# A change to a kernel

A Trainium2 kernel in Tile for eight cores. Each change is traced through the code before it is run; then its result is given, and at the end why.

## The inputs

From the reference program:

~~~python
D_MODEL = 1024
BATCH = 1
SEQ = 1024
DEPTH = 2
CTX_LEN = 256
GRID_W = 64
ROPE_BASE = 10000.0
NORM_EPS = 1e-6
NEG_INF = -1e30
A_HEADS = 8
A_KV_HEADS = 2
A_HEAD_DIM = 64
A_WIDTH = A_HEADS * A_HEAD_DIM
A_KV_WIDTH = A_KV_HEADS * A_HEAD_DIM
WINDOW = 128
A_BLOCK = 128
B_GROUPS = 8
B_WIDTH = D_MODEL // 2
B_GROUP_DIM = B_WIDTH // B_GROUPS
CHUNK = 128
EVEN_MIX = A_WIDTH + B_WIDTH
EVEN_SPLITS = [A_WIDTH, A_WIDTH + A_KV_WIDTH, A_WIDTH + 2 * A_KV_WIDTH,
               A_WIDTH + 2 * A_KV_WIDTH + B_WIDTH, A_WIDTH + 2 * A_KV_WIDTH + 2 * B_WIDTH]
EVEN_IN = A_WIDTH + 2 * A_KV_WIDTH + 2 * B_WIDTH + EVEN_MIX
C_HEADS = 16
C_NOPE = 64
C_ROPE = 32
C_V = 64
Q_RANK = 256
KV_RANK = 128
C_WIDTH = C_HEADS * C_V
ODD_SPLITS = [Q_RANK, Q_RANK + KV_RANK, Q_RANK + KV_RANK + C_ROPE]
ODD_IN = Q_RANK + KV_RANK + C_ROPE + C_WIDTH
Q_BLOCK = 128
N_EVEN = (DEPTH + 1) // 2
N_ODD = DEPTH // 2
kernel_name = 'hybrid_dit_window_gmlp_mla'
_drawn_inputs = setup_float32
def setup_float32(seed: int = 0) -> dict:
    key = jax.random.key(0)
    ks = jax.random.split(key, 24)
    f32 = jnp.float32
    def nrm(k, shape, s=1.0):
        return jax.random.normal(k, shape, f32) * s
    def w(k, shape, fan_in, g=1.0):
        return nrm(k, shape, g * fan_in ** -0.5)
    def gain(k, shape):
        return 1.0 + nrm(k, shape, 0.05)
    return {
        'x': nrm(ks[0], (BATCH, SEQ, D_MODEL)),
        'c': nrm(ks[1], (BATCH, D_MODEL)),
        'ctx': nrm(ks[2], (BATCH, CTX_LEN, D_MODEL)),
        'c_ctx': nrm(ks[3], (D_MODEL,)),
        'norm_g': gain(ks[4], (DEPTH, D_MODEL)),
        'w_ada': w(ks[5], (DEPTH, D_MODEL, 3 * D_MODEL), D_MODEL, 0.5),
        'b_ada': nrm(ks[6], (DEPTH, 3 * D_MODEL), 0.02),
        'w_in0': w(ks[7], (N_EVEN, D_MODEL, EVEN_IN), D_MODEL),
        'sink0': nrm(ks[8], (N_EVEN, A_HEADS), 0.5),
        'gm_ln_g': gain(ks[9], (N_EVEN, B_WIDTH)),
        'gm_ln_b': nrm(ks[10], (N_EVEN, B_WIDTH), 0.02),
        'gm_ws': w(ks[11], (N_EVEN, B_GROUPS, CHUNK, CHUNK), CHUNK),
        'gm_bs': 1.0 + nrm(ks[12], (N_EVEN, B_GROUPS, CHUNK), 0.02),
        'w_out0': w(ks[13], (N_EVEN, EVEN_MIX, D_MODEL), EVEN_MIX),
        'w_in1': w(ks[14], (N_ODD, D_MODEL, ODD_IN), D_MODEL),
        'q_norm': gain(ks[15], (N_ODD, Q_RANK)),
        'w_qb': w(ks[16], (N_ODD, Q_RANK, C_HEADS * (C_NOPE + C_ROPE)), Q_RANK),
        'kv_norm': gain(ks[17], (N_ODD, KV_RANK)),
        'w_kvb': w(ks[18], (N_ODD, KV_RANK, C_HEADS * (C_NOPE + C_V)), KV_RANK),
        'w_out1': w(ks[19], (N_ODD, C_WIDTH, D_MODEL), C_WIDTH),
        'final_g': gain(ks[20], (D_MODEL,)),
    }
def setup_float32(seed=0):
    import zlib
    import numpy as np
    out = dict(_drawn_inputs(seed))
    spreads = {}
    factors = {'ctx': 6.076,
     'norm_g': 4.853,
     'b_ada': 4.366,
     'sink0': 8.0,
     'gm_ln_g': 8.0,
     'gm_ln_b': 8.0,
     'gm_bs': 8.0,
     'q_norm': 8.0,
     'w_qb': 3.225,
     'kv_norm': 8.0}
    for name, (base, spread) in spreads.items():
        noise = np.random.default_rng([zlib.crc32(name.encode()), seed]).standard_normal(out[name].shape)
        drawn = base * np.exp(spread * noise) if base else spread * noise
        out[name] = __import__('jax').numpy.asarray(drawn.astype(out[name].dtype))
    for name, factor in factors.items():
        out[name] = (out[name] * factor).astype(out[name].dtype)
    return out
def setup_inputs():
    return {k: jnp.asarray(v).astype(jnp.bfloat16) for k, v in setup_float32(0).items()}
~~~

## The kernel

This version passes the check below. Parts that the changes do not touch are left out, as marked.

~~~python
from contextlib import ExitStack
import numpy as np
import ml_dtypes
from concourse import mybir
import concourse.bass as bass
F32, F16, BF = mybir.dt.float32, mybir.dt.float16, mybir.dt.bfloat16
ACTF = mybir.ActivationFunctionType
ALU = mybir.AluOpType
AX = mybir.AxisListType
G8 = [list(range(8))]
ALL = ("core_a", "core_b", "hbm")
EPS = 1e-6
# ... lines 13 to 31 stand in the diff
def input_shard_spec():
    return {
        "x": (None, ALL, None),
        "ctx": (None, ALL, None),
        "w_ada": (None, None, ALL),
        "b_ada": (None, ALL),
        "w_qb": (None, None, ALL),
        "w_kvb": (None, None, ALL),
    }
def _rope_tables(pos_row, pos_col, d):
    half = d // 2
    inv = 10000.0 ** (-np.arange(half // 2, dtype=np.float32) / (half // 2))
    ar = pos_row[:, None].astype(np.float32) * inv[None]
    ac = pos_col[:, None].astype(np.float32) * inv[None]
    ang = np.concatenate([ar, ar, ac, ac], 1)
    return np.cos(ang).T, np.sin(ang).T
def _rot(d):
    half = d // 2
    q = half // 2
    r = np.zeros((d, d), np.float32)
# ... lines 52 to 56 left out
def _tables():
    n = 1024
    row, col = np.arange(n) // 64, np.arange(n) % 64
    c64, s64 = _rope_tables(row, col, 64)
    c32, s32 = _rope_tables(row, col, 32)
    cs = np.zeros((8, 128, 256), np.float32)
    kp = np.zeros((8, 64, 128), np.float32)
    mk = np.zeros((8, 128, 512), np.float32)
    i = np.arange(128)
    ii = np.zeros((128, 384), np.float16)
    ii[:, 0:128] = np.eye(128)
    ii[0:64, 128:192] = _rot(64)
    ii[64:128, 192:256] = _rot(64)
    ii[:, 256:384] = np.eye(128).astype(ml_dtypes.bfloat16).view(np.float16)
    sel = np.zeros((128, 2, 64), np.float16)
    for h in range(2):
        for j in range(32):
            sel[32 * h + j, h, 32 * h + j] = 1.0
            sel[64 + 32 * h + j, h, 32 * h + j] = 1.0
    for p in range(8):
        sl = slice(p * 128, p * 128 + 128)
        for g in (0, 64):
            cs[p, g : g + 64, 0:128] = c64[:, sl]
            cs[p, g : g + 64, 128:256] = s64[:, sl]
        kp[p, 0:32] = c32[:, sl]
        kp[p, 32:64] = s32[:, sl]
        prev = np.where(i[None, :] >= i[:, None], 0.0, -1e30)
        nxt = np.where(i[None, :] <= i[:, None], 0.0, -1e30)
        if p == 0:
            prev[:] = -1e30
        if p == 7:
            nxt[:] = -1e30
        mk[p, :, 0:128] = prev
        mk[p, :, 128:256] = nxt
        mk[p, :, 256:384] = prev.T
        mk[p, :, 384:512] = nxt.T
# ... lines 93 to 99 stand in the diff
    mm = T.matmul
    act = S.activation
    tid, tsel, tcs, tkp, tmk, tq1 = (nc.inline_tensor(t, name=f"tab{i}") for i, t in enumerate(_tables()))
    x, ctx = ins["x"], ins["ctx"]
    with tc.sbuf_pool(name="sb", bufs=1) as sb, ExitStack() as es_late, ExitStack() as es_early:
        cur = [es_early.enter_context(tc.sbuf_pool(name="ea", bufs=1))]
        wk = es_early.enter_context(tc.sbuf_pool(name="wke", bufs=2))
        es_ps = ExitStack()
        ps = es_ps.enter_context(tc.psum_pool(name="ps", bufs=3))
        def t1(shape, dt, name):
            return (sb if name in BASE else cur[0]).tile(shape, dt, name=name)
        def pt(tag, shape=(128, 512), dt=F32):
            return ps.tile(list(shape), dt, name="p_" + tag, tag=tag, bufs={"s": 3, "st": 3, "o": 2}[tag])
        ET = mybir.EngineType
        es_man = ExitStack()
        es_man.enter_context(tc.manual_schedule(engines={ET.PE, ET.DVE, ET.Activation, ET.Pool, ET.SP}))
        if True:
# ... lines 117 to 119 left out
            P.dma_start(out=cc[0:8, :], in_=ins["c"][0, :].rearrange("(a b) -> a b", b=128))
            P.dma_start(out=cc[8:16, :], in_=ins["c_ctx"][:].rearrange("(a b) -> a b", b=128))
# ... lines 122 to 127 left out
            D.dma_start(out=xt[:], in_=x[0])
            S.dma_start(out=tid_s[:], in_=tid[:])
            D.dma_start(out=xo[:], in_=ctx[0])
            D.dma_start(out=wada[0][:], in_=ins["w_ada"][0].rearrange("(k p) n -> p k n", p=128))
            S.dma_start(out=cb[0:6, :], in_=ins["b_ada"][:, :].rearrange("l (a b) -> (l a) b", b=128))
            S.dma_start(out=cb[6:22, :], in_=ins["norm_g"][:, :].rearrange("l (a b) -> (l a) b", b=128))
            S.preload_act_table_set("gelu_and_others")
            ident, rot64, identb = tid_s[:, 0:128], tid_s[:, 128:256], tid_s[:, 256:384].bitcast(BF)
            W0 = ins["w_in0"][0].rearrange("(k p) n -> p k n", p=128)
            W = ins["w_out0"][0].rearrange("(i p) n -> p i n", p=128)
            W1 = ins["w_in1"][0].rearrange("(k p) n -> p k n", p=128)
# ... lines 139 to 145 left out
            D.dma_start(out=wkv[:], in_=W0[:, :, 512:768])
            P.dma_start(out=cb2[0:2, :], in_=ins["q_norm"][:, :].rearrange("l (a b) -> (l a) b", b=128))
            P.dma_start(out=cb2[2:3, :], in_=ins["kv_norm"][:, :])
            pid = D.partition_id()
            cs0 = t1([128, 256], F16, "cs0")
            D.dma_start(out=cs0[:], in_=tcs[bass.ds(pid, 1), :, :].rearrange("a p f -> (a p) f"))
            wsn = t1([128, 8, 128], BF, "wsn")
            half = t1([128, 8], F32, "half")
            P.memset(half[:], -0.5)
            eps_t = t1([128, 1], F32, "eps_t")
# ... lines 156 to 163 stand in the diff
            held.append(D.dma_start(out=tmk_s[:], in_=tmk[bass.ds(pid, 1), :, :].rearrange("a p f -> (a p) f")))
            wsc = t1([32, 8, 128], BF, "wsc")
            held.append(D.dma_start(out=wsc[:], in_=ins["gm_ws"][0, :, bass.ds((pid % 4) * 32, 32), :].rearrange("g p q -> p g q")))
            sinkB = t1([128, 8], BF, "sinkB")
            sinkC = t1([128, 2], BF, "sinkC")
            lnG = t1([128, 512], BF, "lnG")
            lnB = t1([128, 512], BF, "lnB")
            held.append(D.dma_start(out=lnG[:], in_=ins["gm_ln_g"][0].partition_broadcast(128)))
            held.append(D.dma_start(out=wsn[:], in_=ins["gm_ws"][0].rearrange("g p q -> p g q")))
            held_b.append(D.dma_start(out=wvv[:], in_=W0[:, :, 1280:1792]))
# ... lines 174 to 181 stand in the diff
            D.dma_start(out=w1[:, :, 0:416], in_=W1[:, :, 0:416])
            D.dma_start(out=wo0[:, :, 512:1024], in_=W[:, :, 512:1024])
            tkp_s = t1([128, 128], F16, "tkp_s")
            D.dma_start(out=tkp_s[64:128, :], in_=tkp[bass.ds(pid, 1), :, :].rearrange("a p f -> (a p) f"))
            wqb = t1([128, 2, 192], BF, "wqb")
            D.dma_start(out=wqb[:], in_=ins["w_qb"][0].rearrange("(k p) n -> p k n", p=128))
            wkvb = t1([128, 256], BF, "wkvb")
            D.dma_start(out=wkvb[:], in_=ins["w_kvb"][0])
            D.dma_start(out=w1[:, :, 416:1440], in_=W1[:, :, 416:1440])
            sel = t1([128, 2, 64], F16, "sel")
            D.dma_start(out=sel[:], in_=tsel[:])
            cs1 = t1([128, 1024], F16, "cs1")
            D.dma_start(out=cs1[:], in_=tq1[:])
        def after(insts, dep, why):
            for i in insts:
                tc.add_manual_dep(i.ins, dep.ins.name, mybir.DependencyInfo(mybir.DependencyClass.Sync, mybir.DependencyReason.DATA), reason=why)
        def order(b, a):
            tc.add_manual_dep(b.ins, a.ins.name, mybir.DependencyInfo(mybir.DependencyClass.NoSync, mybir.DependencyReason.DATA), reason="order")
        qA = [t1([128, 4, 128], F16, f"qA{g}") for g in range(2)]
# ... lines 201 to 203 left out
        for q_ in (qA, qC, kW, kC):
            V.memset(q_[0][64:128], 0.0)
            V.memset(q_[1][0:64], 0.0)
        for k_ in (kW, kC):
            V.memset(k_[0][64:65], 1.0)
            V.memset(k_[1][0:1], 1.0)
# ... lines 210 to 227 left out
        def x_rs(i):
            r = xts[i][1]
            P.tensor_tensor(out=rsd[0:r, i : i + 1], in0=ssq[0:r, i : i + 1], in1=half[0:r, 0:1], op=ALU.pow)
# ... lines 231 to 233 left out
        def x_tr(i):
            r = xts[i][1]
            px = pt("st", (128, 8, r), F16)
            for k in range(8):
                T.transpose(px[:, k, :], xns[i][0:r, 128 * k : 128 * k + 128], ident[0:r, 0:r])
            V.tensor_copy(hT[:, :, 128 * i : 128 * i + r], px[:])
        def x_raw(i):
            t, r = xts[i]
            pr = pt("s", (128, 8, r), BF)
            for k in range(8):
                T.transpose(pr[:, k, :], t[0:r, 128 * k : 128 * k + 128], identb[0:r, 0:r])
            S.copy(xT[:, :, 128 * i : 128 * i + r], pr[:])
        pcc = pt("o", (128, 16), BF)
        T.transpose(pcc[:], cc[:], identb[0:16, 0:16])
# ... lines 248 to 254 left out
        V.scalar_tensor_tensor(out=cond[:], in0=th[:], scalar=1.0, in1=cT[:], op0=ALU.add, op1=ALU.mult)
# ... lines 256 to 258 left out
        T.transpose(pcb[:, 16:38], cb[0:22, :], identb[0:22, 0:22])
# ... lines 260 to 267 left out
        def ada_out(l, pm):
            m = t1([128, 6], F32, f"m{l}")
            bias = cbT[:, 16 + 3 * l : 19 + 3 * l].unsqueeze(2).to_broadcast([128, 3, 2])
# ... lines 271 to 289 left out
        after(held, m0i, "exchange goes first")
        x_rs(1)
        P.dma_start(out=sinkB[:], in_=ins["sink0"][0].partition_broadcast(128))
# ... lines 293 to 300 left out
        A0, B0, G0 = ada_cols(0)
        V.tensor_tensor(out=hT[:, :, 128:160], in0=hT[:, :, 128:160], in1=A0[:, :, 1:2].to_broadcast([128, 8, 32]), op=ALU.mult)
        V.tensor_tensor(out=hT[:, :, 128:160], in0=hT[:, :, 128:160], in1=B0[:, :, 1:2].to_broadcast([128, 8, 32]), op=ALU.add)
        for k in range(8):
            if k in (3, 4, 5):
                act(hT[:, k, 0:128], hT[:, k, 0:128], ACTF.Identity, scale=A0[:, k, 0:1], bias=B0[:, k, 0:1])
            else:
                (V if k < 2 else P).tensor_scalar(out=hT[:, k, 0:128], in0=hT[:, k, 0:128], scalar1=A0[:, k, 0:1], scalar2=B0[:, k, 0:1], op0=ALU.mult, op1=ALU.add)
# ... lines 309 to 318 left out
        for k in range(8):
            mm(pv0[:], wkv[:, k, 128:256], hT[:, k, :], start=(k == 0), stop=(k == 7))
        pkr = pt("s", (128, 128))
        mm(pkr[:], rot64, kraw[:], start=True, stop=True)
        S.copy(kvx[:, 1, :], pv0[:])
        kt1 = t1([128, 128], F16, "kt1")
        kt2 = t1([128, 128], F16, "kt2")
        V.tensor_tensor(out=kt1[:], in0=kraw[:], in1=cs0[:, 0:128], op=ALU.mult)
        V.tensor_tensor(out=kt2[:], in0=pkr[:], in1=cs0[:, 128:256], op=ALU.mult)
        kvi = V.tensor_tensor(out=kvx[:, 0, 0:128], in0=kt1[:], in1=kt2[:], op=ALU.add)
        gather([(kv_all[:].rearrange("p r a f -> p r (a f)"), kvx[:].rearrange("p a f -> p (a f)"))])
        after(held_b, kvi, "exchange goes first")
        lv = {}
        vsel = t1([128, 4, 128], F16, "vsel")
        qs = t1([128, 4, 160], F16, "qs")
        qt1 = t1([128, 4, 128], F16, "qt1")
        qt2 = t1([128, 4, 128], F16, "qt2")
        mxs = t1([128, 8, 2], F32, "mxs")
        mxc = t1([128, 2], F32, "mxc")
        mx8 = t1([128, 8], F32, "mx8")
        nm = t1([128, 10], F16, "nm")
        es = t1([128, 10], F32, "es")
        gv = [t1([128, 512], F16, f"gv{j}") for j in range(2)]
        vvc = t1([128, 4, 32], F16, "vvc")
# ... lines 343 to 347 left out
        wsT = t1([128, 8, 128], BF, "wsT")
        wsT2 = t1([128, 8, 32], BF, "wsT2")
        cat = t1([128, 8, 160], F16, "cat")
        aR = t1([128, 8, 64], F16, "aR")
        acR = t1([128, 2, 2, 64], F16, "acR")
        den = t1([128, 10], F32, "den")
        rin = t1([128, 10], F32, "rin")
        pat = t1([128, 4, 128], F16, "pat")
        pac = t1([128, 4, 2, 32], F16, "pac")
        vvs = t1([128, 4, 4, 32], F16, "vvs")
# ... lines 358 to 363 stand in the diff
        wins = [bass.ds((pidv + 7) % 8, 1), bass.ds((pidv + 1) % 8, 1)]
        def o_O(n, d):
            lv["O", n] = py = pt("st", (128, 160))
            out_proj(py, n, range(4))
        def out_proj(py, n, ks):
            for k in ks:
# ... lines 370 to 383 stand in the diff
            for g in range(2):
                S.copy(kW[g][rows[g], 256:384], kvx[rows[g], 0, 0:128])
        def o_KS(a, d):
            for j, sl in enumerate(wins):
                for g in range(2):
                    V.tensor_copy(kW[g][rows[g], 128 * j : 128 * j + 128], kv_all[rows[g], sl, 0, 0:128].rearrange("p a f -> p (a f)"))
        def o_VS(a, d):
            for j, sl in enumerate(wins):
                V.tensor_copy(vsel[:, j, :], kv_all[:, sl, 1, 0:128].rearrange("p a f -> p (a f)"))
        def o_KC(a, d):
            for g in range(2):
                S.copy(kC[g][rows[g], :].rearrange("p (r f) -> p r f", f=32), kv_all[rows[g], :, 0, 128:160])
        def o_VC(a, d):
            S.copy(vsel[:, 2:4, :].rearrange("p a f -> p (a f)").rearrange("p (r f) -> p r f", f=32), kv_all[:, :, 1, 128:160])
        def o_Q(hf, d):
            lv["Q", hf] = pq = pt("o", (128, 2, 160))
            for i in range(2):
                for k in range(8):
                    for g in range(2):
                        c = 256 * g + 64 * (2 * hf + i)
                        mm(pq[rows[g], i, :], wq[:, k, c : c + 64], hT[:, k, :], start=(k == 0), stop=(k == 7), tile_position=(0, 64 * g), skip_group_check=True)
        def o_QS(hf, d):
            S.mul(qs[:, 2 * hf : 2 * hf + 2, :], lv["Q", hf][:], 0.125)
# ... lines 407 to 409 left out
        def o_QX(hf, d):
            h2 = slice(2 * hf, 2 * hf + 2)
            V.tensor_tensor(out=qt1[:, h2, :], in0=qs[:, h2, 0:128], in1=cs0[:, 0:128].unsqueeze(1).to_broadcast([128, 2, 128]), op=ALU.mult)
        def o_QY(hf, d):
            h2 = slice(2 * hf, 2 * hf + 2)
            V.tensor_tensor(out=qt2[:, h2, :], in0=lv["QR", hf][:], in1=cs0[:, 128:256].unsqueeze(1).to_broadcast([128, 2, 128]), op=ALU.mult)
        def o_QA(hf, d):
            h2 = slice(2 * hf, 2 * hf + 2)
            for g in range(2):
                V.tensor_tensor(out=qA[g][rows[g], h2, :], in0=qt1[rows[g], h2], in1=qt2[rows[g], h2], op=ALU.add)
        def o_QC(hf, d):
            h2 = slice(2 * hf, 2 * hf + 2)
            for g in range(2):
                S.copy(qC[g][rows[g], h2, :], qs[rows[g], h2, 128:160])
        def o_SC(a, d):
            lv["SC"] = psc = pt("o", (128, 2, 256))
            for g in range(2):
                mm(psc[:, g, :], qC[g][:].rearrange("p i q -> p (i q)"), kC[g][:], start=True, stop=True)
        def o_RC(a, d):
            V.tensor_reduce(out=mxc[:], in_=lv["SC"][:], axis=AX.X, op=ALU.max)
        def o_S(h, d):
            g, i = h // 4, h % 4
            lv["S", h] = pa = pt("s")
            mm(pa[:, 0:384], qA[g][:, i, :], kW[g][:], start=True, stop=False, skip_group_check=True)
            mm(pa[:, 0:256], identb, tmk_s[:, 0:256], start=False, stop=True, skip_group_check=True)
            mm(pa[:, 384:512], qA[g][:, i, :], kC[g][:, 0:128], start=True, stop=True, skip_group_check=True)
        def o_R(h, d):
            V.tensor_reduce(out=mxs[:, h, 0:1], in_=lv["S", h][:], axis=AX.X, op=ALU.max)
        def o_SB(g, d):
            lv["SB", g] = pb = pt("st", (128, 4, 128))
            for i in range(4):
                mm(pb[:, i, :], qA[g][:, i, :], kC[g][:, 128:256], start=True, stop=True)
# ... lines 442 to 454 left out
        def o_NP(g, d):
            lv["NP", g] = pm_ = pt("s")
            for i in range(4):
                mm(pm_[:, 128 * i : 128 * i + 128], nm[:, 4 * g + i : 4 * g + i + 1].to_broadcast([128, 128]), ident, start=True, stop=True)
        def o_NQ(g, d):
            r = one_rows[g]
            S.copy(qA[g][r : r + 1, :, :], lv["NP", g][r : r + 1, :].rearrange("p (i q) -> p i q", i=4))
        def o_NC(g, d):
            lv["NC", g] = pt("o", (128, 128))
            mm(lv["NC", g][:], nm[:, 8 + g : 9 + g].to_broadcast([128, 128]), ident, start=True, stop=True)
# ... lines 465 to 467 left out
        def o_VT(a, d):
            if a == 0:
                lv["VT0"] = pvt = pt("st", (128, 4, 128), F16)
                for j in range(4):
                    T.transpose(pvt[:, j, :], vsel[:, j, :], ident)
            else:
                lv["VT1"] = pvo = pt("st", (128, 128), F16)
                T.transpose(pvo[:], kvx[:, 1, 0:128], ident)
        def o_VA(a, d):
            if a == 0:
                pvt = lv["VT0"]
                S.copy(vx[:, 0:2, :, 0:64], pvt[:, 0:2].rearrange("p b (g c) -> p b g c", g=2))
                S.copy(vx[:, 3:5, :, 0:64], pvt[:, 2:4].rearrange("p b (g c) -> p b g c", g=2))
            else:
                S.copy(vx[:, 2, :, 0:64], lv["VT1"][:].rearrange("p (g c) -> p g c", g=2))
        def o_VVC(a, d):
            lv["VVC"] = pvc = pt("o", (128, 4, 32))
# ... lines 485 to 487 left out
        def o_GVC(a, d):
            lv["GVC"] = act(vvc[:], lv["VVC"][:], ACTF.Gelu)
        def o_AD(a, d):
            lv["AD"] = pt("o", (128, 6))
            ada_mm(1, lv["AD"])
        def o_AM(a, d):
            lv["m1"], lv["AM"] = ada_out(1, lv["AD"])
        def o_XV(a, d):
            gather([(vvc_all[:].rearrange("p r a f -> p r (a f)"), vvc[:].rearrange("p a f -> p (a f)")), (M[1][:], lv["m1"][:])])
            for i_ in ("GVC", "AM"):
                after(held_c, lv[i_], "exchange goes first")
        def o_VV(a, d):
            lv["VV"] = pvv = pt("st")
            for k in range(8):
                mm(pvv[:], hT[:, k, 0:128], wvv[:, k, :], start=(k == 0), stop=(k == 7))
        def o_GVV(a, d):
            act(gv[0][:], lv["VV"][:], ACTF.Gelu)
# ... lines 505 to 507 left out
                for k in range(8):
                    c = 128 * (2 * a + i)
                    mm(pu[:, i, :], wu[:, k, c : c + 128], hT[:, k, :], start=(k == 0), stop=(k == 7))
        def o_GU(a, d):
            act(ug[:, 2 * a : 2 * a + 2, :], lv["U", a][:], ACTF.Gelu)
        def o_PL(a, d):
            S.preload_act_table_set("exp_and_others")
        def o_ES(a, d):
            act(es[:], es[:], ACTF.Exp)
# ... lines 517 to 528 stand in the diff
                mm(pc[:, kb, :], kC[g][:, 128 * kb : 128 * kb + 128], qC[g][:], start=True, stop=True)
        def o_EC(g, d):
            lv["EC", g] = ec = wk.tile([128, 2, 128], F16, name="pe0c")
            act(ec[:], lv["TC", g][:], ACTF.Exp)
        def o_AV(g, d):
            lv["AV", g] = po = pt("o", (128, 4, 65))
            for i in range(4):
                for kb in range(5):
                    mm(po[:, i, :], lv["E", g, kb][:, 128 * i : 128 * i + 128], vx[:, kb, g, :], start=(kb == 0), stop=(kb == 4))
        def o_AN(g, d):
# ... lines 539 to 541 left out
            V.tensor_tensor(out=aR[:, c, :], in0=po[:, :, 0:64], in1=rin[:, c].unsqueeze(2).to_broadcast([128, 4, 64]), op=ALU.mult)
        def o_AC(g, d):
            lv["AC", g] = poc = pt("o", (128, 65))
            for kb in range(2):
                mm(poc[:], lv["EC", g][:, kb, :], vx[:, 3 + kb, g, :], start=(kb == 0), stop=(kb == 1))
# ... lines 547 to 552 left out
        def o_PT(a, d):
            lv["PT"] = patp = pt("s", (128, 4, 128), F16)
            for i in range(4):
                T.transpose(patp[:, i, :], aR[:, 2 * i : 2 * i + 2].rearrange("p g c -> p (g c)"), ident)
        def o_PU(a, d):
            S.copy(pat[:], lv["PT"][:])
        def o_PC(a, d):
            lv["PC"] = pacp = pt("s", (128, 4, 2, 32), F16)
            for g in range(2):
                T.transpose(pacp[:, 2 * g : 2 * g + 2].rearrange("p m d q -> p (m d q)"), acR[:, g].rearrange("p d c -> p (d c)"), ident)
        def o_PD(a, d):
            S.copy(pac[:], lv["PC"][:])
        def o_WT(a, d):
# ... lines 566 to 568 left out
            for g in range(8):
                T.transpose(pw[:, g, :], w_[:, g, :], identb[0:n, 0:n])
        def o_WU(a, d):
            (S.copy if a == 0 else V.tensor_copy)((wsT, wsT2)[a][:], lv["WT", a][:])
        def vsrc(j):
            return gv[0][:] if j == 0 else lv["PV"][:].rearrange("p a f -> p (a f)")
# ... lines 575 to 578 left out
        def o_BP(j, d):
            P.tensor_tensor(out=brs[:, j : j + 1], in0=brs[:, j : j + 1], in1=half[:, 0:1], op=ALU.pow)
        def o_BA(j, d):
            V.tensor_scalar(out=gv[j][:], in0=vsrc(j), scalar1=bmv[:, j, 0:1], scalar2=brs[:, j : j + 1], op0=ALU.subtract, op1=ALU.mult)
            V.tensor_tensor(out=gv[j][:], in0=gv[j][:], in1=lnG[:], op=ALU.mult)
            V.tensor_tensor(out=gv[j][:], in0=gv[j][:], in1=lnB[:], op=ALU.add)
        def o_VX(a, d):
            V.tensor_copy(vvs[:], vvc_all[:, bass.ds((pidv // 4) * 4, 4), :, :].rearrange("p r a f -> p a r f"))
        def o_PV(a, d):
            lv["PV"] = pvs = pt("s", (128, 4, 128), F16)
            for j in range(4):
                T.transpose(pvs[:, j, :], vvs[:, j].rearrange("p r f -> p (r f)"), ident)
        def o_G(a, d):
            lv["G", a] = pg = pt("st", (128, 2, 160))
            for i in range(2):
                ch = 2 * a + i
                for k in range(8):
                    mm(pg[:, i, :], wg[:, k, 128 * ch : 128 * ch + 128], hT[:, k, :], start=(k == 0), stop=(k == 7))
        def o_GT(a, d):
            lv["GT", a] = tg = wk.tile([128, 2, 160], F16, name="tg")
            act(tg[:], lv["G", a][:], ACTF.Tanh, scale=0.5)
        def o_GS(a, d):
            V.scalar_tensor_tensor(out=sg[:, 2 * a : 2 * a + 2, :], in0=lv["GT", a][:], scalar=1.0, in1=lv["G", a][:], op0=ALU.add, op1=ALU.mult)
        def o_GM(a, d):
            c = slice(2 * a - 4, 2 * a - 2)
            V.tensor_tensor(out=ug[:, c, :], in0=ug[:, c, :], in1=sg[:, 2 * a : 2 * a + 2, :], op=ALU.mult)
        def o_Z(jp, d):
            lv["Z", jp] = pz = pt("s", (128, 2, 160))
# ... lines 607 to 619 stand in the diff
            V.scalar_tensor_tensor(out=cat[:, 0:4, 0:128], in0=pat[:], scalar=1.0 / 32, in1=sg[:, 0:4, 0:128], op0=ALU.mult, op1=ALU.mult)
        def o_CB(a, d):
            for e in range(2):
                V.scalar_tensor_tensor(out=cat[rows[e], 0:4, 128:160], in0=pac[rows[e], :, e, :], scalar=1.0 / 32, in1=sg[rows[e], 0:4, 128:160], op0=ALU.mult, op1=ALU.mult)
        def issue(order, table):
            for name in order.split():
                kind = name if name in table else name.rstrip("0123456789.")
                a, _, d = name[len(kind) :].partition(".")
                table[kind](int(a or 0), int(d or 0))
        issue(ORDER0, {k[2:]: f for k, f in locals().items() if k.startswith("o_")})
        pcb = pt("o", (128, 48), BF)
        T.transpose(pcb[:, 38:41], cb2[:], identb[0:3, 0:3])
        V.tensor_copy(cbT[:, 38:41], pcb[:, 38:41])
        es_early.close()
        cur[0] = es_late.enter_context(tc.sbuf_pool(name="la", bufs=1, reuse_waits="tile"))
        wk = es_late.enter_context(tc.sbuf_pool(name="wkl", bufs=2, reuse_waits="tile"))
        wo1 = t1([128, 8, 1024], BF, "wo1")
        fgC = t1([128, 256], BF, "fgC")
        wo1v = ins["w_out1"][0].rearrange("(k p) n -> p k n", p=128)
        D.dma_start(out=wo1[:, 0:4, :], in_=wo1v[:, 0:4, :])
# ... lines 640 to 645 stand in the diff
        P.memset(x1[:, :, 128:130], 1.0)
        V.tensor_copy(x1a[:, :, 128:130], B1)
        wkp = t1([128, 8, 128], BF, "wkp")
        P.memset(wkp[:, :, 0:64], 0.0)
        P.tensor_copy(wkp[:, :, 64:96], w1[:, :, 384:416])
        wr = wkp[:, :, 96:128].rearrange("p k (b s j) -> p k b s j", b=2, s=2)
        wsr = w1[:, :, 384:416].rearrange("p k (b s j) -> p k b s j", b=2, s=2)
        for b in range(2):
            P.tensor_copy(wr[:, :, b, 1, :], wsr[:, :, b, 0, :])
            P.tensor_scalar(out=wr[:, :, b, 0, :], in0=wsr[:, :, b, 1, :], scalar1=-1.0, scalar2=None, op0=ALU.mult)
# ... lines 656 to 658 left out
        P.tensor_scalar(out=cbq[:], in0=cbT[:, 38:40], scalar1=float(96.0 ** -0.5), scalar2=None, op0=ALU.mult)
        wqf = t1([128, 2, 192], F16, "wqf")
        for j in range(2):
            P.tensor_scalar(out=wqf[:, j], in0=wqb[:, j], scalar1=cbq[:, j : j + 1], scalar2=None, op0=ALU.mult)
        wqs = wqf[:].rearrange("p j (h c) -> p j h c", h=2)
        wpe = t1([128, 2, 2, 2, 32], F16, "wpe")
        for h in range(2):
            src = wqs[:, :, h, 64:96]
            P.tensor_copy(wpe[:, :, 0, h, :], src)
            dst = wpe[:, :, 1, h, :].rearrange("p j (b s i) -> p j b s i", b=2, s=2)
            srs = src.rearrange("p j (b s i) -> p j b s i", b=2, s=2)
            for b in range(2):
                P.tensor_copy(dst[:, :, b, 1, :], srs[:, :, b, 0, :])
                P.tensor_scalar(out=dst[:, :, b, 0, :], in0=srs[:, :, b, 1, :], scalar1=-1.0, scalar2=None, op0=ALU.mult)
        wkf = t1([128, 2, 2, 64], F16, "wkf")
        P.tensor_scalar(out=wkf[:], in0=wkvb[:].rearrange("p (h s c) -> p s h c", h=2, s=2), scalar1=cbT[:, 40:41], scalar2=None, op0=ALU.mult)
        P.memset(KT[0][96:97], 1.0)
        P.memset(KT[1][0:32], 0.0)
        P.memset(KT[1][0:1], 1.0)
        cat1 = t1([128, 8, 128], F16, "cat1")
        fold = t1([128, 128], F32, "fold")
        P.tensor_copy(fold[:, 0:32], ident[:, 0:32])
        for m in range(1, 4):
            P.tensor_tensor(out=fold[:, 0:32], in0=fold[:, 0:32], in1=ident[:, 32 * m : 32 * m + 32], op=ALU.add)
        P.tensor_scalar(out=fold[:, 0:32], in0=fold[:, 0:32], scalar1=1.0 / 1024, scalar2=None, op0=ALU.mult)
        P.tensor_copy(fold[:, 32:128].rearrange("p (a b) -> p a b", a=3), fold[:, 0:32].unsqueeze(1).to_broadcast([128, 3, 32]))
        v1 = t1([128, 10, 2, 65], F16, "v1")
        P.memset(v1[:, :, :, 64:65], 1.0)
# ... lines 687 to 712 left out
        def lat(n):
            kw = dict(start=(n == 0), stop=(n == 7))
            mm(pss[:], ones_b[:], sqs.pop(n)[:], **kw)
            mm(pkv[:], w1[:, n, 256:384], x1a[:, n, :], **kw)
            for j in range(2):
                mm(pqa[j][:], w1[:, n, 128 * j : 128 * j + 128], x1a[:, n, 0:129], **kw)
            mm(pkp[:], wkp[:, n, :], x1a[:, n, :], **kw)
        for n in range(8):
# ... lines 721 to 727 left out
            V.tensor_scalar(out=x1a[:, n, 130:162], in0=x1[:, n, 130:162], scalar1=A1[:, n, 1:2], scalar2=None, op0=ALU.mult)
            act(x1a[:, n, 0:128], x1[:, n, 0:128], ACTF.Copy, scale=A1[:, n, 0:1])
# ... lines 730 to 748 left out
        V.tensor_tensor(out=kvr[:], in0=pkv[:], in1=rs1h[:], op=ALU.mult)
        act(sqk[:, 0:128], kvr[:, 0:128], ACTF.Square, bias=bl[:, 0:1])
        act(sqk[:, 128:160], kvr[:, 130:162], ACTF.Square, bias=bl[:, 1:2])
        V.tensor_tensor(out=kpr[64:128, :], in0=pkp[64:128, :], in1=rs1h[64:128, :], op=ALU.mult)
        V.tensor_scalar(out=kpr[64:128, 0:128], in0=kpr[64:128, 0:128], scalar1=bl[64:128, 2:3], scalar2=None, op0=ALU.add)
        V.tensor_tensor(out=kp1[64:96, :], in0=kpr[64:96, 0:128], in1=tkp_s[64:96, :], op=ALU.mult)
        V.tensor_tensor(out=kp2[64:96, :], in0=kpr[96:128, 0:128], in1=tkp_s[96:128, :], op=ALU.mult)
        V.tensor_tensor(out=kpe[64:96, 0:128], in0=kp1[64:96, :], in1=kp2[64:96, :], op=ALU.add)
        V.tensor_scalar(out=kpe[64:96, 128:160], in0=kpr[64:96, 130:162], scalar1=bl[64:96, 3:4], scalar2=None, op0=ALU.add)
        psk = pt("st", (128, 160))
        mm(psk[:], ones_b[:], sqk[:], start=True, stop=True)
# ... lines 760 to 767 left out
        for j in range(2):
            mm(psq[:], ones_b[:], sqq[:, j, :], start=(j == 0), stop=(j == 1))
        gate(5, 3)
        V.scalar_tensor_tensor(out=kvn[:, 0:128], in0=kvr[:, 0:128], scalar=bl[:, 0:1], in1=rk[:, 0:128], op0=ALU.add, op1=ALU.mult)
        V.scalar_tensor_tensor(out=kvn[:, 128:160], in0=kvr[:, 130:162], scalar=bl[:, 1:2], in1=rk[:, 128:160], op0=ALU.add, op1=ALU.mult)
# ... lines 773 to 787 left out
        after(late, trig, "exchange goes first")
        for i0, n in gsp:
            V.tensor_tensor(out=g1[:, i0 : i0 + n, :], in0=pgs[i0][:], in1=rs1h[:, 0:129].unsqueeze(1).to_broadcast([128, n, 129]), op=ALU.mult)
# ... lines 791 to 803 left out
        def alloc(key, tag, shape, dt=F32):
            live[key] = p2(tag, shape, dt)
            p_ = live[key]
            if key in FILL:
                flat = p_[:] if len(shape) == 2 else p_[:].rearrange("p a b -> p (a b)")
# ... lines 809 to 811 left out
            return p_
        def k_a(a, d):
            p_ = alloc("KA", "s", (128, 1024))
            for c in (0, 512):
                mm(p_[:, c : c + 512], wk2, kf[:, c : c + 512], start=True, stop=True)
        def k_b(a, d):
            mm(alloc("KB", "st", (128, 256))[:], wk2, kf[:, 1024:1280], start=True, stop=True)
        def k_copy(eng, h, i):
            c, n = KCOL[i]
            p_ = live["KA"][64 * h : 64 * h + 64, c : c + n] if i < 2 else live["KB"][64 * h : 64 * h + 64, :]
            eng(KTf[h][64 * h : 64 * h + 64, c : c + n], p_)
        def v_mm(i, d):
            nb = 4 if i < 2 else 2
            p_ = alloc(f"V{i}", "st", (128, nb, 128))
            for b in range(nb):
                kb = 4 * i + b
                mm(p_[:, b, :], kf[:, 128 * kb : 128 * kb + 128], wv, start=True, stop=True)
        def v_copy(i, d):
            p_ = live.pop(f"V{i}")
            nb = p_.shape[1]
            S.copy(v1[:, 4 * i : 4 * i + nb, :, 0:64], p_[:].rearrange("p b (h c) -> p b h c", h=2))
        def q_a(t, d):
            p_ = alloc(f"QA{t}", "o", (128, 256))
            for j in range(2):
                mm(p_[:], wpe[:, j].rearrange("p a h c -> p (a h c)"), qcols(t, j), start=(j == 0), stop=(j == 1))
# ... lines 837 to 839 left out
        def q_b(t, d):
            p_ = alloc(f"QB{t}", "o", (128, 2, 256))
            pr = live.pop(f"prod{t}")
            for j in range(2):
                for h in range(2):
                    mm(p_[64 * h : 64 * h + 64, h, :], wqs[:, j, h, 0:64], qcols(t, j), start=(j == 0), stop=(j == 1), tile_position=(0, 64 * h), skip_group_check=True)
            for h in range(2):
                e = 64 - 64 * h
                mm(p_[e : e + 64, h, :], sel[:, h], pr[:], start=True, stop=True, tile_position=(0, e), skip_group_check=True)
        def q_copy(t, h):
            S.copy(QT[h][:, 256 * t : 256 * t + 256], live[f"QB{t}"][:, h, :])
        def g_b(i, d):
            i0, n = gsp[i]
            g_ = g1[:, i0 : i0 + n, :]
            P.tensor_tensor(out=g_[:, :, 0:128], in0=g_[:, :, 0:128], in1=g_[:, :, 128:129].to_broadcast([128, n, 128]), op=ALU.add)
# ... lines 855 to 860 left out
        def w_g(i, d):
            k, n = i // 2, 512 * (i % 2)
            P.tensor_tensor(out=w1g[:, k, n : n + 512], in0=wo1[:, k, n : n + 512], in1=gB[:, n : n + 512], op=ALU.mult)
        KR, KT1, MR = (96, 128), (97, 128), (96, 0)
        def qsl(u, e=None):
            t = u // 2
            return slice(256 * t, 256 * t + 256) if e is None else slice(256 * t + 128 * e, 256 * t + 128 * e + 128)
        def s_mm(u, d):
            h = u % 2
            p_ = alloc(f"S{u}.{d}", "s", (128, 1024))
            if d < 2:
                for c in (0, 512):
                    mm(p_[:, c : c + 512], QT[h][0 : KR[h], qsl(u, d)], KTf[h][0 : KR[h], c : c + 512], start=True, stop=True)
            else:
                for e in range(2):
                    mm(p_[:, 256 * e : 256 * e + 256], QT[h][0 : KR[h], qsl(u, e)], KTf[h][0 : KR[h], 1024:1280], start=True, stop=True)
# ... lines 877 to 887 left out
        def m_mm(u, d):
            nm1 = live.pop(f"nm{u}")
            for b in range(2):
                mm(live[f"S{u}.2"][:, 512 + 128 * b : 640 + 128 * b], nm1[:, b : b + 1].to_broadcast([128, 128]), ident, start=True, stop=True)
# ... lines 892 to 894 left out
        def t_mm(u, i):
            h = u % 2
            p_ = alloc(f"T{u}.{i}", "st", (128, 2, 256))
            for d in range(2):
                kb = 2 * i + d
                mm(p_[:, d, :], KTf[h][0 : KT1[h], 128 * kb : 128 * kb + 128], QT[h][0 : KT1[h], qsl(u)], start=True, stop=True)
        def e_xp(u, i):
            e_ = wk.tile([128, 2, 256], F16, name="pe1", bufs=15)
            act(e_[:], live.pop(f"T{u}.{i}")[:], ACTF.Exp)
            live[f"E{u}.{i}"] = e_
        def a_v(u, d):
            h = u % 2
            pl = [live.pop(f"E{u}.{i}") for i in range(5)]
            po = alloc(f"A{u}", "o", (128, 2, 65))
            for b in range(2):
                for kb in range(10):
                    mm(po[:, b, :], pl[kb // 2][:, kb % 2, 128 * b : 128 * b + 128], v1[:, kb, h, :], start=(kb == 0), stop=(kb == 9))
        def a_norm(u, d):
# ... lines 913 to 915 left out
            V.tensor_tensor(out=o16[u // 2][:, :, u % 2, :], in0=po[:, :, 0:64], in1=ri[:].unsqueeze(2).to_broadcast([128, 2, 64]), op=ALU.mult)
        def x_t(t, d):
            p_ = alloc(f"XT{t}", "o", (128, 2, 128), F16)
            for b in range(2):
                T.transpose(p_[:, b, :], o16[t][:, b].rearrange("p h c -> p (h c)"), ident)
# ... lines 921 to 926 left out
                i_ = cc.remote_dma_broadcast_einops(oA[:], live[f"oT{t}"][:], remote_sem=cc.sems[0], rearrange="R p (S f) -> S p R f", sizes={"S": 8})
                cc.wait_inc(cc.sems[0], i_, acquire=[oA[:]])
            live[f"oA{t}"] = oA
        def c_mul(t, d):
            a = PR * t
            (V if t == NP - 1 else P).tensor_tensor(out=cat1[:, :, a : a + PR], in0=live.pop(f"oA{t}")[:], in1=sg1[:, :, a : a + PR], op=ALU.mult)
        def y_mm(t, d):
            a = PR * t
            py = alloc(f"Y{t}", "o", (128, 256))
            for c in range(2):
                for n in range(4):
                    mm(py[32 * n : 32 * n + 32, 128 * c : 128 * c + 128], x1[:, 2 * n + c, a : a + 32], ident, start=(c == 0), stop=False, tile_position=(0, 32 * n), skip_group_check=True)
            for k in range(8):
                for n in range(4):
                    mm(py[32 * n : 32 * n + 32, :], cat1[:, k, a : a + 32], w1g[:, k, 256 * n : 256 * n + 256], start=False, stop=(k == 7), tile_position=(0, 32 * n), skip_group_check=True)
# ... lines 942 to 952 left out
        def f_p(t, d):
            if t == NP - 1:
                act(live[f"sf{t}"][:, 1:2], live[f"sf{t}"][:, 1:2], ACTF.Exp, scale=-0.5)
            else:
                P.tensor_tensor(out=live[f"sf{t}"][:, 1:2], in0=live[f"sf{t}"][:, 1:2], in1=half[:, 0:1], op=ALU.pow)
# ... lines 958 to 962 left out
        def z_g(t, d):
# ... lines 964 to 966 left out
            with tc.collective(replica_groups=G8, shared_outs=[oall[:]], sems=len(hs)) as cc:
                ii = [cc.remote_dma_broadcast_einops(oall[h], live[f"outr{t}"][h], remote_sem=cc.sems[n], repeat="R p f -> S p R f") for n, h in enumerate(hs)]
                for n, h in enumerate(hs):
                    cc.wait_inc(cc.sems[n], ii[n], acquire=[oall[h]])
            for n in range(4):
                (D if n % 2 or t < NP - 1 else S).dma_start(out=outv[a : a + 32, :, 256 * n : 256 * n + 256], in_=oall[32 * n : 32 * n + 32])
        ops = {
            "KA": k_a, "KB": k_b, "V": v_mm, "VC": v_copy, "QA": q_a, "QP": q_p, "QB": q_b, "QC": q_copy,
            "GB": g_b, "GT": g_t, "GM": g_m, "W": w_g, "S": s_mm, "R": s_max, "N": n_max, "M": m_mm, "MC": m_copy,
            "T": t_mm, "E": e_xp, "A": a_v, "B": a_norm, "XT": x_t, "XC": x_c, "XG": x_g, "C": c_mul,
            "Y": y_mm, "YS": y_sq, "F": f_mm, "FV": f_v, "FP": f_p, "PE": table, "Z": z_mul, "ZG": z_g,
# ... lines 978 to 984 left out
~~~

## The check

Each version is built for the chip and then run in the instruction-level simulator with its race detector on. The run must end, and the outputs must be finite and agree with the reference within bounds. A version can fail by a data race, a semaphore race, a deadlock, NaN or inf, wrong values, a read of memory that it has not written, or a refusal by the build. The simulator fills memory that was never written with NaN and refuses most reads of bytes that still belong to an earlier tile. Tile gives a tile its slot at its first write; tiles of one tag take their slots in the order in which the code first writes them, while other ready work may be reordered; a deadlock over slots is found when the kernel is built.

## Change 1, to the kernel above

~~~diff
--- before.py
+++ after.py
@@ -13,19 +13,19 @@
 NP, PR = 4, 32
 ORDER0 = """
 KO Q0 VT1 Q1 QS0 VA1 QC0 QX0 KC VS QR0 KS WT0 QS1 VC QY0 WT1 QC1 QX1 VT0 QA0 WU0 QR1 WU1 S0 QY1 VA0 S1 QA1 S4 R0 SB1 R1 SB0 S2 RB1 VV R2 RB0 R4 S7 GVV
-AD R7 S5 BN0 S3 AM SC R5 BP0 S6 R3 VVC RC U1 R6 GVC XV NM U0 GU1 VX NP0 MA GU0 PV NQ0 NC0 PG1 PL BN1 T0.0 NP1 BA0 T0.1 BP1 NQ1 E0.0 T0.2 E0.1 BA1 T0.3
-ES E0.2 T0.4 E0.4 ND0 T1.0 E0.3 NC1 Z0 E1.0 ND1 TC1 PH1 T1.1 EC1 TC0 AV0 E1.1 EC0 T1.2 AN0 AC1 T1.3 E1.2 G2 AO1 E1.3 T1.4 GT2 AC0 G0 E1.4 AO0 GS2 GM2
-AV1 ZC0 GT0 PC GS0 G1 PD AN1 PT GT1 G3 PU GS1 CB PG0 CA GT3 Z1 PH0 GS3 O0 PN GM3 O1 ZC1 O2
+AD R7 S5 BN0 S3 AM SC R5 BP0 S6 R3 VVC RC U1 R6 GVC XV NM U0 GU1 VX NP0 MA GU0 PV NQ0 NC0 PL BN1 T0.0 NP1 BA0 T0.1 BP1 NQ1 E0.0 EX0.0 T0.2 E0.1 EX0.1
+BA1 T0.3 ES E0.2 T0.4 E0.4 ND0 T1.0 E0.3 NC1 Z0 E1.0 EX1.0 ND1 TC1 T1.1 EC1 TC0 AV0 E1.1 EX1.1 EC0 T1.2 AN0 AC1 T1.3 E1.2 G2 AO1 E1.3 T1.4 GT2 AC0 G0
+E1.4 AO0 GS2 GM2 AV1 ZC0 GT0 PC GS0 G1 PD AN1 PT GT1 G3 PU GS1 CB PG0 CA GT3 Z1 GS3 O0 PN GM3 O1 ZC1 O2
 """
 ORDER = """
-KA W6 QA0 K0b V1 W2 QP0 K1b KB K0a QB0 K1c K1a W4 K0c QA1 QC0.0 QP1 QC0.1 S0.0 VC1 GB1 S0.1 R0.0 W0 GT1 QB1 QA2 QC1.1 R0.1 W8 QC1.0 S0.2 V2 V0 VC2
-R0.2 W15 VC0 S1.0 N0 R1.0 M0 W9 MC0 S1.1 QP2 T0.0 W5 R1.1 S1.2 E0.0 T0.1 QB2 E0.1 W12 T0.2 R1.2 QC2.0 S2.0 QC2.1 E0.2 N1 R2.0 W1 M1 T0.3 MC1 T0.4 E0.3
-S2.1 E0.4 W11 GM1 S2.2 R2.1 T1.0 T1.1 E1.0 W13 QA3 E1.1 R2.2 T1.2 S3.0 E1.2 N2 W14 QP3 M2 T1.3 R3.0 MC2 T1.4 E1.3 S3.1 GB2 E1.4 T2.0 R3.1 S3.2 W7 GT2
-T2.1 QB3 E2.0 GM2 W10 QC3.0 S4.0 QC3.1 R3.2 E2.1 T2.2 A1 N3 E2.2 R4.0 W3 M3 T2.3 MC3 T2.4 E2.3 GB0 B1 S4.1 E2.4 T3.0 R4.1 S4.2 GT0 A2 E3.0 T3.1 R4.2
-S5.0 E3.1 GM0 T3.2 T3.3 N4 R5.0 E3.2 M4 A0 MC4 E3.3 T3.4 B0 S5.1 E3.4 B2 S5.2 R5.1 T4.0 T4.1 E4.0 XT0 A3 E4.1 R5.2 T4.2 XC0 B3 T4.3 E4.2 XG0 S6.0 N5
-E4.3 M5 T4.4 R6.0 MC5 XT1 E4.4 T5.0 C0 S6.1 E5.0 S6.2 XC1 R6.1 T5.1 XG1 T5.2 E5.1 Y0 E5.2 R6.2 N6 C1 S7.0 YS0 M6 F0 T5.3 MC6 FV0 R7.0 T5.4 E5.3 FP0
-S7.1 E5.4 T6.0 Z0 E6.0 S7.2 R7.1 Y1 ZG0 R7.2 T6.1 YS1 T6.2 N7 E6.1 M7 F1 MC7 FV1 T6.3 E6.2 FP1 E6.3 T6.4 Z1 E6.4 T7.0 A5 ZG1 E7.0 T7.1 B5 T7.2 E7.1 A4
-E7.2 T7.3 B4 T7.4 E7.3 XT2 A6 XC2 E7.4 XG2 B6 PE A7 B7 C2 XT3 XC3 Y2 XG3 YS2 C3 F2 FV2 FP2 Z2 Y3 ZG2 YS3 F3 FV3 FP3 Z3 ZG3
+KA W6 QA0 K1a V0 W0 V1 QP0 VC0 K0a QB0 K0b GB1 QA1 QC0.0 KB QC0.1 GB2 S0.0 K0c K1c K1b QP1 W7 R0.0 GT2 S0.1 GT1 QB1 VC1 W5 R0.1 QA2 QC1.0 S0.2 QC1.1
+V2 W11 R0.2 VC2 S1.0 N0 QP2 M0 W8 GM1 MC0 QB2 R1.0 S1.1 QC2.0 W15 QC2.1 T0.0 QA3 R1.1 E0.0 S1.2 T0.1 W14 T0.2 E0.1 R1.2 S2.0 E0.2 W9 N1 T0.3 QP3 M1
+R2.0 T0.4 MC1 QB3 E0.4 W12 S2.1 E0.3 GM2 S2.2 QC3.0 R2.1 T1.0 QC3.1 W10 T1.1 E1.0 A0 E1.1 R2.2 T1.2 W2 S3.0 E1.2 N2 B0 M2 T1.3 R3.0 MC2 W1 T1.4 E1.3
+S3.1 E1.4 T2.0 W4 R3.1 S3.2 E2.0 A1 T2.1 W13 R3.2 T2.2 E2.1 S4.0 N3 B1 E2.2 M3 GB0 T2.3 R4.0 MC3 T2.4 E2.3 XT0 W3 S4.1 E2.4 T3.0 XC0 R4.1 T3.1 E3.0
+XG0 S4.2 A2 GT0 R4.2 E3.1 T3.2 S5.0 E3.2 N4 GM0 M4 T3.3 R5.0 MC4 C0 T3.4 E3.3 S5.1 E3.4 T4.0 R5.1 S5.2 E4.0 T4.1 Y0 E4.1 R5.2 T4.2 N5 B2 YS0 M5 T4.3
+E4.2 F0 S6.0 FV0 MC5 E4.3 FP0 T4.4 R6.0 S6.1 E4.4 T5.0 T5.1 E5.0 Z0 S6.2 R6.1 E5.1 ZG0 T5.2 A3 E5.2 T5.3 B3 S7.0 E5.3 R6.2 XT1 T5.4 XC1 A4 N6 R7.0
+E5.4 XG1 M6 A5 MC6 B4 S7.1 B5 C1 T6.0 R7.1 XT2 T6.1 E6.0 Y1 E6.1 XC2 S7.2 XG2 YS1 T6.2 R7.2 E6.2 F1 T6.3 N7 FV1 E6.3 T6.4 FP1 M7 C2 MC7 Z1 E6.4 T7.0
+ZG1 Y2 E7.0 T7.1 YS2 T7.2 E7.1 F2 E7.2 FV2 T7.3 FP2 E7.3 T7.4 Z2 E7.4 A6 ZG2 PE A7 B6 B7 XT3 XC3 XG3 C3 Y3 YS3 F3 FV3 FP3 Z3 ZG3
 """
 FILL = {"A7": 5}
 BASE = set("A1 g1h gB g16 cc cb cb2 tid_s sel zw tmk_s wo0 w1 wqb wkvb cs1 tkp_s half eps_t ones_b cbT cond xT cat x1 th thc wada1 M0 M1 A0 m0 m1".split())
@@ -93,7 +93,9 @@
     order = np.array([r * 128 + a + k for a in range(0, 128, PR) for r in range(8) for k in range(PR)])
     q1 = np.concatenate([c32[:, order]] * 2 + [s32[:, order]] * 2, 0)
     f = np.float16
-    return ii, sel, cs.astype(f), kp.astype(f), mk.astype(ml_dtypes.bfloat16), q1.astype(f)
+    mb = mk.astype(ml_dtypes.bfloat16)
+    mb[:, :, 256:512] = np.where(mk[:, :, 256:512] < 0, 0, 0x7FFF).astype(np.uint16).view(ml_dtypes.bfloat16)
+    return ii, sel, cs.astype(f), kp.astype(f), mb, q1.astype(f)
 def kernel(tc, ins, outs):
     nc = tc.nc
     V, S, P, T, D = nc.vector, nc.scalar, nc.gpsimd, nc.tensor, nc.sync
@@ -156,8 +158,7 @@
             P.memset(eps_t[:], EPS)
             ones_b = t1([128, 128], BF, "ones_b")
             P.memset(ones_b[:], 1.0)
-            bs1 = t1([128, 8, 160], BF, "bs1")
-            P.memset(bs1[:], 0.0)
+            bsB = t1([128, 4, 160], BF, "bsB")
             held, held_b, held_c = [], [], []
             held.append(D.dma_start(out=wq[:], in_=W0[:, :, 0:512]))
             tmk_s = t1([128, 512], BF, "tmk_s")
@@ -174,8 +175,9 @@
             held_b.append(D.dma_start(out=wada[1][:], in_=ins["w_ada"][1].rearrange("(k p) n -> p k n", p=128)))
             held_b.append(D.dma_start(out=wu[:], in_=W0[:, :, 768:1280]))
             held_c.append(D.dma_start(out=lnB[:], in_=ins["gm_ln_b"][0].partition_broadcast(128)))
-            held_c.append(D.dma_start(out=bs1[0:1, :, 0:128], in_=ins["gm_bs"][0].partition_broadcast(1)))
-            held_c.append(D.dma_start(out=bs1[0:1, :, 128:160], in_=ins["gm_bs"][0, :, bass.ds((pid % 4) * 32, 32)].partition_broadcast(1)))
+            for e in range(2):
+                held_c.append(D.dma_start(out=bsB[64 * e : 64 * e + 64, :, 0:128], in_=ins["gm_bs"][0, e::2].partition_broadcast(64)))
+                held_c.append(D.dma_start(out=bsB[64 * e : 64 * e + 64, :, 128:160], in_=ins["gm_bs"][0, e::2, bass.ds((pid % 4) * 32, 32)].partition_broadcast(64)))
             held_c.append(D.dma_start(out=wg[:, :, 0:512], in_=W0[:, :, 1792:2304]))
             held_c.append(D.dma_start(out=wg[:, :, 512:1024], in_=W0[:, :, 2304:2816]))
             D.dma_start(out=wo0[:, :, 0:512], in_=W[:, :, 0:512])
@@ -358,6 +360,7 @@
         sg = t1([128, 8, 160], F16, "sg")
         g1h = t1([128, 8], F16, "g1h")
         gB = t1([128, 1024], F16, "gB")
+        gd = nc.dram_tensor("gate_row", [1024], F16)
         g16 = t1([128, 8, 2], F32, "g16")
         pidv = V.partition_id()
         rows = (slice(0, 64), slice(64, 128))
@@ -370,14 +373,10 @@
                 mm(py[:], wo0[:, k, 128 * n : 128 * n + 128], cat[:, k, :], start=(k == 0), stop=(k == 7))
         def o_MA(a, d):
             lv["A1"], lv["B1"], lv["G1"] = ada_cols(1)
-            V.tensor_copy(g1h[:], lv["G1"][:, :, 0])
+            V.tensor_scalar_mul(g1h[:], lv["G1"][:, :, 0], 0.5)
             V.tensor_scalar_mul(g16[:], G0, 16.0)
         def o_PG(a, d):
-            lv["PG", a] = pgb = pt("o")
-            for n in range(4):
-                mm(pgb[:, 128 * n : 128 * n + 128], g1h[:, 4 * a + n : 4 * a + n + 1].to_broadcast([128, 128]), ident, start=True, stop=True)
-        def o_PH(a, d):
-            S.mul(gB[:, 512 * a : 512 * a + 512], lv["PG", a][:], 0.5)
+            lv["PG"] = P.dma_start(out=gd[:].rearrange("(n p) -> p n", p=128), in_=g1h[:])
         def o_PN(a, d):
             S.preload_act_table_set("natural_log_exp_and_others")
         def o_KO(a, d):
@@ -517,12 +516,14 @@
         def o_T(g, kb):
             lv["T", g, kb] = p_ = pt("st")
             k_ = kW[g][:, 128 * kb : 128 * kb + 128] if kb < 3 else kC[g][:, 128 * kb - 384 : 128 * kb - 256]
-            mm(p_[:], k_, qA[g][:], start=True, stop=(kb >= 2))
-            if kb < 2:
-                mm(p_[:], identb, tmk_s[:, 256 + 128 * kb : 384 + 128 * kb].unsqueeze(1).to_broadcast([128, 4, 128]), start=False, stop=True)
+            mm(p_[:], k_, qA[g][:], start=True, stop=True)
         def o_E(g, kb):
             lv["E", g, kb] = e_ = wk.tile([128, 512], F16, name="pe0", bufs=10)
             act(e_[:], lv["T", g, kb][:], ACTF.Exp)
+        def o_EX(g, kb):
+            e_ = lv["E", g, kb][:].bitcast(mybir.dt.uint16).rearrange("p (i q) -> p i q", i=4)
+            k_ = tmk_s[:, 256 + 128 * kb : 384 + 128 * kb].bitcast(mybir.dt.uint16).unsqueeze(1).to_broadcast([128, 4, 128])
+            P.tensor_tensor(out=e_, in0=e_, in1=k_, op=ALU.bitwise_and)
         def o_TC(g, d):
             lv["TC", g] = pc = pt("st", (128, 2, 128))
             for kb in range(2):
@@ -607,13 +608,11 @@
             for jj in range(2):
                 j = 2 * jp + jj
                 for e in range(2):
-                    r = rows[e]
                     ch = slice(128 * j + 64 * e, 128 * j + 64 * e + 64)
-                    kw = dict(tile_position=(0, 64 * e), skip_group_check=True)
-                    mm(pz[r, jj, 0:128], gv[0][:, ch], wsT[:, 2 * j + e, :], start=True, stop=False, **kw)
-                    mm(pz[r, jj, 0:128], ones_b[:, 0:64], bs1[:, 2 * j + e, 0:128], start=False, stop=True, **kw)
-                    mm(pz[r, jj, 128:160], gv[1][:, ch], wsT2[:, 2 * j + e, :], start=True, stop=False, **kw)
-                    mm(pz[r, jj, 128:160], ones_b[:, 0:64], bs1[:, 2 * j + e, 128:160], start=False, stop=True, **kw)
+                    kw = dict(start=True, stop=False, tile_position=(0, 64 * e), skip_group_check=True)
+                    mm(pz[rows[e], jj, 0:128], gv[0][:, ch], wsT[:, 2 * j + e, :], **kw)
+                    mm(pz[rows[e], jj, 128:160], gv[1][:, ch], wsT2[:, 2 * j + e, :], **kw)
+            mm(pz[:], identb, bsB[:, 2 * jp : 2 * jp + 2, :], start=False, stop=True, skip_group_check=True)
         def o_ZC(jp, d):
             V.scalar_tensor_tensor(out=cat[:, 4 + 2 * jp : 6 + 2 * jp, :], in0=lv["Z", jp][:], scalar=1.0 / 32, in1=ug[:, 2 * jp : 2 * jp + 2, :], op0=ALU.mult, op1=ALU.mult)
         def o_CA(a, d):
@@ -640,6 +639,8 @@
         late = [D.dma_start(out=wo1[:, 4:8, :], in_=wo1v[:, 4:8, :])]
         for n in range(4):
             late.append(D.dma_start(out=fgC[32 * n : 32 * n + 32, :], in_=ins["final_g"][256 * n : 256 * n + 256].partition_broadcast(32)))
+        pgh = P.dma_start(out=gB[:], in_=gd[:].partition_broadcast(128))
+        after([pgh], lv["PG"], "row is written first")
         A1, B1 = lv["A1"], lv["B1"]
         x1 = t1([128, 8, 162], F16, "x1")
         x1a = t1([128, 8, 162], F16, "x1a")
~~~

### Trace

1. Hunks in order.
- ORDER0 loses PG1, PH0 and PH1, keeps PG0 later on, and gains EX0.0, EX0.1, EX1.0 and EX1.1. ORDER is rewritten (tags "s", "st", "o", "pe1").
- `_tables`: columns 256:512 of the mask become uint16 patterns 0 or 0x7FFF, stored as bf16.
- `bs1` [128,8,160] and its memset go; `bsB` [128,4,160] comes in, filled by four DMAs in `held_c`.
- `gd`, a DRAM row of 1024 F16. `o_MA` now scales `g1h` by 0.5, `o_PG` becomes a Pool DMA, and `o_PH` goes.
- `o_T` drops its mask matmul. `o_EX` ANDs the exponentials ("pe0", bufs 10) on Pool.
- `o_Z` issues four matmuls per `jj` with `start=True, stop=False`, then one matmul over all of `pz` ("s", one bank).
- `pgh` reads `gd` back into `gB`.

2. ORDER0 names. `issue` strips digits and dots, so "EX0.1" gives kind "EX", a=0, d=1, which calls `o_EX(0, 1)`. No "PH" token remains and "PG0" maps to `o_PG`. E0.0 precedes EX0.0, E0.1 precedes EX0.1, and both come before AV0; EX1.0 and EX1.1 come before AV1. Blocks kb 2 to 4 get no EX and had no mask before. `pe0` has 10 buffers for 2 x 5 tiles. Closed.

3. Mask bits. For a masked cell, `mk < 0` gives 0; otherwise 0x7FFF. The exponential is F16 and non-negative, so AND with 0x7FFF keeps it and AND with 0 clears it. Does dropping the additive mask allow an overflow? The running maximum is still taken in `o_R` from `pa`, whose columns 0:256 receive `tmk_s[:, 0:256]`, so a masked score may exceed the maximum and its Exp may go to inf in F16. The bits 0x7C00 AND 0 are 0, so the inf does not reach `o_AV`. The bf16 view of 0x7FFF is a NaN, but after this hunk columns 256:512 are read only in `o_EX`, as uint16; `o_S` reads 0:256. No inf or NaN survives into a sum.

4. `o_EX` operands: `e_` and `tmk_s` are both SBUF, viewed as uint16, shapes [128,4,128] against a broadcast [128,1→4,128]. No PSUM operand reaches Pool. Whether Pool accepts a 16-bit `bitwise_and` the Trainium skill does not say; this stays a small open risk. The write to `e_` follows the ScalarE write of the same tile and precedes the matmul read, and both are tracked dependencies.

5. Gate row. `g1h[p, n]` goes to `gd[n*128 + p]`, and the broadcast gives `gB[:, 128n + q] = g1h[q, n]`. The old code put the same at `512*a + 128*n`, times 0.5, and the 0.5 now sits in `o_MA`. MA precedes PG0 in ORDER0. Is the DRAM read ordered after the write? The skill's DMA page says two DMAs on one queue are not ordered and that the completion semaphore is needed. `after([pgh], lv["PG"], "row is written first")` adds a Sync dependency, which supplies it. The first reader of `gB` is W6 in ORDER, issued after `pgh` is traced, so it waits on that tile's write. Closed.

6. `bsB` contents. `gm_bs[0, e::2]` is [4,128], with row j holding group 2j+e, broadcast to 64 partitions at 64e. The old code used `bs1[:, 2 * j + e, ...]` on `rows[e]`, so the group indexing agrees. All 128 partitions and both column ranges 0:128 and 128:160 are written by the four DMAs, so the dropped memset is not missed. The tile is half the size of the old one, so space shrinks.

7. ORDER, slots by hand. First trips: KA, then K1a, K0a and K0b before S0.0, which needs `KTf[0]` columns 0:1024 and QC0.0; K1b follows S0.0 and precedes S1.0. KA and S0.0 overlap on "s", and S0.1 comes after K1b. On "o", QB0 and QA1 overlap, QC0.0 and QC0.1 free one, then QB1 follows QP1. In the middle, A2 comes after E2.4 and B2 before A3. A3 finds E3, E4, E5.0 and E5.1 live, 12 of 15 `pe1` tiles. At the end, A6 follows E6.4 and A7 follows E7.4. All sixteen W tokens precede Y0, and GM0 precedes C0. The pool `p2` is in a left-out part, so its buffer counts cannot be confirmed, but no printed pair needs more than two live.

8. `o_Z`. `pz` is (128, 2, 160) F32: 320 columns, 1280 bytes, one bank. For jp=0 the instructions on partitions 0:64 (e=0) are:
- jj=0: `pz[0:64, 0, 0:128]`, columns 0:128, start=True.
- jj=0: columns 128:160, start=True.
- jj=1: columns 160:288, start=True.
- jj=1: columns 288:320, start=True.
Partitions 64:128 (e=1) get the same list. Then `mm(pz[:], identb, bsB[:, 2 * jp : 2 * jp + 2, :], start=False, stop=True, ...)` covers columns 0:320.
Question: are the written-bits still set over all 320 columns when that last matmul runs?

9. The skill's PSUM page states that a matmul with the first flag clears the bits, not the data, over the whole 2 KiB bank times the 32-partition quadrants it writes, then sets them for its own columns. Tracing the bits in quadrants 0 and 1:
- after the first: columns 0:128 set;
- after the second: all cleared, 128:160 set;
- after the third: only 160:288 set;
- after the fourth: only 288:320 set.
Quadrants 2 and 3 end the same way, since e=1 has its own four starts; column placement `tile_position=(0, 64)` keeps them apart from e=0.

10. The last matmul has start=False. In columns 288:320 the bit is set and the bias is added. In columns 0:288 the bit is clear, so it overwrites: the product of `gv` with `wsT` is lost and only the bias remains. TensorE matmuls land in issue order, so this does not depend on schedule.
Could the clear be narrower than a bank? `y_mm` of the unchanged code argues against that: there c=0 writes columns 0:128 with start=True and c=1 writes columns 128:256 with start=False, the first write there, which is right only if the start cleared the neighbouring columns. The old `o_Z` followed each start at once with its own start=False matmul, so a later clear hurt nothing. `skip_group_check=True` keeps the group check off this sequence.

11. Size of the error. `o_ZC` multiplies `pz` by `ug` and writes `cat[:, 4:8]`, half of the even mix. The normalized `gv` carries `gm_ln_g` of about 8, and `gm_ws` has fan-in 128, so the lost term has a spread near 8, beside a bias near 8 with spread about 0.16. For 288 of 320 columns in both Z0 and Z1 the spatial mix becomes a near-constant. The values stay finite.

12. Weighing. The written-bits fault in `o_Z` is certain on every schedule. The Pool 16-bit AND and the inf in masked exponentials are only possible troubles. The forecast is a run that ends with finite outputs that differ well beyond the bounds.

Verdict before the run: it gives wrong values (chance of passing: 4 in 100).

### Result

The version produced NaN or inf.

~~~text
concourse.bass_interp.WorkerFailure: Worker process crashed during simulation: 1 (exit code 1), 2 (exit code 1), 3 (exit code 1), 4 (exit code 1), 5 (exit code 1), 6 (exit code 1), 7 (exit code 1), 8 (exit code 1)
Worker 1 raised bass_rust.NonfiniteError: tab4 has 8256 nan elements, 12.59765625%
(The other workers' errors are in this exception's `raised`, and on stderr.)
~~~

## Why change 1 failed

Another version passed the same check. Against the failing version (the hunks that bear on the fault; 4 others are left out):

~~~diff
--- before.py
+++ after.py
@@ -94,7 +94,7 @@
     q1 = np.concatenate([c32[:, order]] * 2 + [s32[:, order]] * 2, 0)
     f = np.float16
     mb = mk.astype(ml_dtypes.bfloat16)
-    mb[:, :, 256:512] = np.where(mk[:, :, 256:512] < 0, 0, 0x7FFF).astype(np.uint16).view(ml_dtypes.bfloat16)
+    mb[:, :, 256:512] = np.where(mk[:, :, 256:512] < 0, 0, 0x3FFF).astype(np.uint16).view(ml_dtypes.bfloat16)
     return ii, sel, cs.astype(f), kp.astype(f), mb, q1.astype(f)
 def kernel(tc, ins, outs):
     nc = tc.nc
@@ -609,9 +610,9 @@
                 j = 2 * jp + jj
                 for e in range(2):
                     ch = slice(128 * j + 64 * e, 128 * j + 64 * e + 64)
-                    kw = dict(start=True, stop=False, tile_position=(0, 64 * e), skip_group_check=True)
-                    mm(pz[rows[e], jj, 0:128], gv[0][:, ch], wsT[:, 2 * j + e, :], **kw)
-                    mm(pz[rows[e], jj, 128:160], gv[1][:, ch], wsT2[:, 2 * j + e, :], **kw)
+                    kw = dict(stop=False, tile_position=(0, 64 * e), skip_group_check=True)
+                    mm(pz[rows[e], jj, 0:128], gv[0][:, ch], wsT[:, 2 * j + e, :], start=(jj == 0), **kw)
+                    mm(pz[rows[e], jj, 128:160], gv[1][:, ch], wsT2[:, 2 * j + e, :], start=False, **kw)
             mm(pz[:], identb, bsB[:, 2 * jp : 2 * jp + 2, :], start=False, stop=True, skip_group_check=True)
         def o_ZC(jp, d):
             V.scalar_tensor_tensor(out=cat[:, 4 + 2 * jp : 6 + 2 * jp, :], in0=lv["Z", jp][:], scalar=1.0 / 32, in1=ug[:, 2 * jp : 2 * jp + 2, :], op0=ALU.mult, op1=ALU.mult)
~~~

`tmk` is the fifth name unpacked from `_tables()`, so it is `tab4`, and it holds `mb`. Change 1 fills columns 256:512 with 0 or 0x7FFF viewed as bf16. In bf16, 0x7FFF has an all-ones exponent and a non-zero mantissa: a NaN. The deciding rule comes from the message: NaN in `tab4`, read as bf16, raises an error, whatever use is planned for the bits.

The count fits one core's [128, 512] slice: 8256 / 65536 = 12.59765625%. 8256 = 128·129/2, the allowed cells of one triangular mask with its diagonal. An edge core has one such mask, its other being all masked; a middle core would have 16512. Worker 1 is therefore likely core 0. The likely reader is the DMA into `tmk_s`, typed BF, whose source is `tmk[bass.ds(pid, 1), :, :]`.

The repair writes 0x3FFF, finite in bf16 (1.9921875). As an AND mask on F16 it drops the sign and the top exponent bit, so it preserves values in [0, 2). Exponentials taken after subtracting a row maximum should stay below that, though the lines forming `nm` are left out.

On a chip this NaN pattern does no harm and only the checker objects: the DMA copies bits without a cast, and `o_EX` reads these columns as uint16 for `bitwise_and`.

The trace in hindsight. Step 3 went wrong. It found that "The bf16 view of 0x7FFF is a NaN" and closed because columns 256:512 "are read only in `o_EX`, as uint16". That skips the load: `D.dma_start(out=tmk_s[:], in_=tmk[bass.ds(pid, 1), :, :]...)` reads all 512 columns as bf16. Step 3 assumed that only arithmetic counts as use, although the check lists "NaN or inf" as a failure without that limit, and the message names a table. The load also comes long before `o_Z`, so this fault is met first whatever step 10 found. Step 12's forecast of a run that ends with finite outputs, and the verdict of wrong values, fall with step 3: all eight workers crashed during simulation.

Steps 8 to 10 agree with the Trainium skill's PSUM page: later `start=True` matmuls clear the bits over the bank and written quadrants, and the last matmul overwrites columns 0:288. That second fault was not run alone. The passing version lacks it: `start=(jj == 0)` for the first matmul and `start=False` for the second leave one clear per half. It would harm a chip by that page, but it is not what this message reports.

To carry over. When raw bit masks are stored in a float-typed table, decode each pattern in that dtype and follow it from the table through its load, not only to the bitwise instruction; the checker rejects a NaN pattern there.
